# A change to a kernel

A Trainium2 kernel in raw Bass. Each change is traced through the code before it is run; then its result is given, and at the end why.

## The inputs

From the reference program:

~~~python
D_MODEL = 1024
BATCH = 1
SEQ = 128
DEPTH = 4
DEC_BATCH = 1
DEC_SEQ = 256
PAST_LEN = 128
GRID_W = 64
N_MIXERS = 3
N_GMLP_LAYERS = (DEPTH + 2) // 3
N_SSD_LAYERS = (DEPTH + 1) // 3
N_HGRN_LAYERS = DEPTH // 3
ALPHA = (2.0 * DEPTH) ** 0.25
BETA = (8.0 * DEPTH) ** -0.25
LN_EPS = 1e-5
GMLP_CHUNK = 128
GMLP_WIDTH = 2 * D_MODEL
GMLP_GROUPS = 8
GMLP_GROUP_DIM = GMLP_WIDTH // GMLP_GROUPS
SSD_INNER = 2 * D_MODEL
SSD_HEADDIM = 64
SSD_HEADS = SSD_INNER // SSD_HEADDIM
SSD_GROUPS = 4
SSD_STATE = 128
SSD_CONV = 3
SSD_CHUNK = 128
SSD_CONV_DIM = SSD_INNER + 2 * SSD_GROUPS * SSD_STATE
SSD_IN_DIM = SSD_INNER + SSD_CONV_DIM + 2 * SSD_HEADS
HGRN_HEADS = 8
HGRN_KDIM = 128
HGRN_VDIM = D_MODEL // HGRN_HEADS
HGRN_KW = HGRN_HEADS * HGRN_KDIM
HGRN_VW = HGRN_HEADS * HGRN_VDIM
HGRN_CHUNK = 64
HGRN_IN_DIM = 3 * HGRN_KW + 2 * HGRN_VW
N_EXPERTS = 16
N_EXPERT_GROUPS = 4
EXPERTS_PER_GROUP = N_EXPERTS // N_EXPERT_GROUPS
TOP_K = 2
D_EXPERT = 256
~~~

The reference program's inputs, by name, type and shape:

~~~text
x_prompt: float32 [1, 128, 1024]
x_sample: float32 [1, 256, 1024]
state_ssd: float32 [1, 1, 2, 32, 64, 128]
state_hgrn: float32 [1, 1, 2, 8, 128, 128]
c: float32 [1, 1024]
c_ctx: float32 [1024]
w_mod: float32 [4, 1024, 6144]
b_mod: float32 [4, 6144]
ln_g: float32 [4, 2, 1024]
ln_b: float32 [4, 2, 1024]
gmlp_w_in: float32 [2, 1024, 4096]
gmlp_ln_g: float32 [2, 2048]
gmlp_ln_b: float32 [2, 2048]
gmlp_w_s: float32 [2, 8, 128, 128]
gmlp_b_s: float32 [2, 8, 128]
gmlp_w_out: float32 [2, 2048, 1024]
ssd_w_in: float32 [1, 1024, 5184]
ssd_conv_w: float32 [1, 3, 3072]
ssd_conv_b: float32 [1, 3072]
ssd_dt_bias: float32 [1, 2, 32]
ssd_a_log: float32 [1, 2, 32]
ssd_d_skip: float32 [1, 32]
ssd_norm_g: float32 [1, 2048]
ssd_w_out: float32 [1, 2048, 1024]
hgrn_w_in: float32 [1, 1024, 5120]
hgrn_lb_logits: float32 [4, 2, 1024]
hgrn_norm_g: float32 [1, 128]
hgrn_w_out: float32 [1, 1024, 1024]
moe_w_router: float32 [1024, 16]
moe_b_router: float32 [16]
moe_w_gu: float32 [4, 16, 1024, 512]
moe_w_down: float32 [4, 16, 256, 1024]
~~~

## The kernel

This version passes the check below. Parts that the changes do not touch are left out, as marked.

~~~python
import math
from contextlib import ExitStack
import concourse.bass as bass
import numpy as np
from concourse import mybir
F32 = mybir.dt.float32
F32R = mybir.dt.float32r
U32 = mybir.dt.uint32
I32 = mybir.dt.int32
BF16 = mybir.dt.bfloat16
ALU = mybir.AluOpType
ACT = mybir.ActivationFunctionType
AX = mybir.AxisListType
P = 128
D = 1024
KD = D // P
LC, LS = 128, 256
T = LC + LS
NT = T // P
DEPTH = 4
ALPHA = (2.0 * DEPTH) ** 0.25
EPS = 1e-5
SEGS = ((0, 0, LC), (1, LC, T))
GW = 2 * D
NE, NG, EG = 16, 4, 4
DE = 256
SH, SP_, SG_, SN = 32, 64, 4, 128
SI = SH * SP_
SSD_IN = 2 * SI + 2 * SG_ * SN + 2 * SH
HH = 8
LEVELS = 7
BIG = 1e30
SUB = 1024
RAW = 4
RING = 8
SPL = 4
MODC = 6 * D // 256
MOD_GROUP = MODC // 6
START_MODS = 2 * MOD_GROUP
V_MODS = (0,) + (2,) * 6 + (0,)
PE_GROUPS = (1,)
# ... lines 42 to 47 stand in the diff
COL, _at = {}, 0
for _n, _w in COLS:
    COL[_n] = _at
    _at += _w
NCOL = _at
def moe_mods(l):
    n = MODC - 2 * MOD_GROUP
    return {j * STEPS // n: j for j in range(n)} if l + 1 < DEPTH else {}
def moe_order(l):
    mods, order = moe_mods(l), []
    for s in range(STEPS):
        order += [("A", s), ("B", s)] + ([("M", mods[s])] if s in mods else []) + ([("D", s - 1)] if s else [])
    return order + [("D", STEPS - 1)]
def stream_plan():
    places, rows, wide = {}, [], []
    def part(name, n, k=KD, w=False):
        for _ in range(n):
            places.setdefault(name, []).append(len(rows))
            rows.append(k)
            wide.append(w)
    for _ in range(MOD_GROUP):
        part(("mod", 0), 1, 0)
        part("mod by PE", 1, -2)
    places["mod", 0] += places["mod by PE"]
    for l in range(DEPTH):
        kind = ("gmlp", "ssd", "hgrn")[l % 3]
        outs, k = 8, 16
        if kind == "gmlp":
            for c in range(8):
                part(("mod", 0), 0 if l else V_MODS[c], 0)
                part((l, "v"), 1)
            part((l, "u"), 8)
        elif kind == "ssd":
            part((l, "dt"), 1); part((l, "xs"), 12); part((l, "z"), 8)
        else:
            part((l, "q"), 4)
            for c in range(8):
                part(("mod", l), 1 if c < MOD_GROUP else 0, 0)
                part((l, "f"), 1)
            part((l, "i"), 4); part((l, "g"), 4)
            outs, k = 4, KD
        for c in range(outs):
            for owner, _ in out_mods(l, c, outs):
                part(("mod", owner), 1, 0)
            part((l, "out"), 1, k)
        for what, _ in moe_order(l):
            part(("mod", l + 1) if what == "M" else (l, what), 1, 0 if what == "M" else -1, True)
    return places, rows, ring_slots(wide)
def ring_slots(wide):
    slots, fills, before, held, count, narrow, i = [], [], [], {}, [0] * RING, 0, 0
    for c, w in enumerate(wide):
        i = i + 1 if w and c and wide[c - 1] else 0
        s = i % RING if w else narrow % RAW
        if w and s < RAW:
            s = (narrow + s) % RAW
        if not w:
            narrow += 1
        slots.append(s)
        count[s] += 1
        fills.append(count[s])
        before.append(held.get(s) if s < RAW or i >= RING else None)
        held[s] = c
    return slots, fills, before
def out_mods(l, c, outs):
    todo = ([(l, MODC - MOD_GROUP + j) for j in range(MOD_GROUP)] if l % 3 < 2 else []) + \
           ([(l + 1, j) for j in range(MOD_GROUP)] if l + 1 < DEPTH else [])
    return todo[c * len(todo) // outs:(c + 1) * len(todo) // outs]
class Chain:
    def __init__(self, eng, sem):
        self.eng, self.sem, self.n = eng, sem, 0
    def link(self, ins):
        self.n += 1
        ins.then_inc(self.sem, 1)
        self.eng.wait_ge(self.sem, self.n)
def trunk(nc, A, O):
# ... lines 123 to 133 left out
    used = {c: n + 1 for n, c in enumerate(whole_at)}
    ctx = ExitStack()
    with ctx:
# ... lines 137 to 162 left out
        ones = fixed("ones", [P, P])
# ... lines 164 to 175 left out
        gbase = fixed("gbase", [P, NG])
        gover = fixed("gover", [P, NG])
        pcol = fixed("pcol", [P, NW])
# ... lines 179 to 201 left out
        thi = at("thi", [P, NT, D], F32R, hoff)
        tlo = at("tlo", [P, NT, D], F32R, hoff + 4 * KD * T)
        iota = ar("iota", [P, NW * P], F32, 36)
        ohi = ar("ohi", [P, NW, D], F32R, 0)
        olo = ar("olo", [P, NW, D], F32R, 24)
        spread = ar("spread", [P, NT, NW * P], F32R, 24)
        xg = ar("xg", [P, NW, KD, P], F32, 48)
        back = ar("back", [P, NW, T], F32R, 48)
        rt = ar("rt", [P, 16, NT, NE], F32, 72)
        rs = ar("rs", [P, 10, NT, NG], F32, 75)
        gone = ar("gone", [P, NT, NG], BF16, 75.5)
        gidx = ar("gidx", [P, 2], I32, 75.5625)
        slot = ar("slot", [P, NT], F32, 75.59375)
        cw8 = ar("cw8", [P, NT, 2 * EG], F32R, 75.625)
        cws = ar("cws", [P, NW, EG], F32, 75.75)
# ... lines 217 to 220 left out
        dslot = yr("dslot", [P, NT, P], F32, 7.5)
# ... lines 222 to 273 left out
        ps = ctx.enter_context(nc.psum_tensor("ps", [P, 8, 512], F32))
        def bank(b):
            return ps[:, b, 0:T]
        raw_in = [sem(f"raw_in{i}") for i in range(RING)]
        hst_out = [sem(f"hst_out{d}") for d in range(2)]
        names = """cols_in x_in consts_set hi_ready lo_ready sub_done w_sub wq_ready mac_step pe_mod_used mod_row mod_summed mod_read cond_ready
# ... lines 280 to 282 left out
            group_ready rank_done slot_ready spread_ready gid_ready cw_ready cws_done cws_ready dslot_ready srow_done srow_ready
            gather_done xg_ready moe_used sg_ready hid_ready hidt_done hidt_ready ohi_ready olo_ready back_ready moe_done
# ... lines 285 to 291 left out
        S = {n: sem(n) for n in names}
# ... lines 293 to 296 left out
        def _(sp):
# ... lines 298 to 337 left out
            for l in range(DEPTH):
# ... lines 339 to 391 left out
                for what, j in moe_order(l):
# ... lines 393 to 395 left out
                    w, e = divmod(j, EG)
                    if w >= NG and not first:
                        sp.wait_ge(S["gid_ready"], l + 1)
                        for i in range(NW - NG):
                            first[NG + i] = sp.value_load(gidx[0:1, i:i + 1], min_val=0, max_val=NE - EG)
                    one = slice(w * EG + e, w * EG + e + 1) if w < NG else bass.ds(first[w] + e, 1)
# ... lines 402 to 408 left out
        def sb(name, j=0):
            part = places[name]
            return 2 * part[j // 2] + j % 2 if j < 2 * len(part) else 2 * part[-1] + 2 + j - 2 * len(part)
# ... lines 412 to 421 left out
        def act_ssd(act, l, feed):
            for j in range(24):
# ... lines 424 to 440 left out
                act.activation(stg[:, j % 2, 1:LC + 1], ps[:, j % 4, 0:LC], ACT.Copy)
                act.activation(stg[:, j % 2, LC + 3:T + 3], ps[:, j % 4, LC:T], ACT.Copy).then_inc(S["stage_ready"], 1)
# ... lines 443 to 448 left out
            for n in range(15):
# ... lines 450 to 452 left out
                act.activation(dst, ps[:, 4 + n % 4, :], ACT.Copy).then_inc(S["xpose_read"], 1)
            for g in range(SG_):
                act.wait_ge(S["cb_done"], g + 1)
                act.activation(cb[:, :, :].rearrange("p t n -> p (t n)"), bank(6 + g % 2), ACT.Copy).then_inc(S["cb_read"], 1)
                for d in range(2):
                    act.wait_ge(S["st_done"], 4 * g + d + 1)
                    act.activation(sce[0][:, d, :, :].rearrange("p a b -> p (a b)"), ps[:, 4 + d, :], ACT.Copy).then_inc(S["stout_read"], 1)
# ... lines 460 to 480 left out
            for j in range(17):
                if j % 2 == 0 and j < 8:
                    feed(sb((l, "z"), SCAN_Z + j // 2) + 3)
                if j % 2 == 0 and 2 <= j < 10:
# ... lines 485 to 488 left out
                    act.activation(szt[:, f % 2, :], bank(f % 4), ACT.Silu).then_inc(S["z_act"], 1)
                if j:
# ... lines 491 to 495 left out
                    act.activation(syh[:, j - 1, :], sgy[:, (j - 1) % 2, :], ACT.Copy).then_inc(S["syh_ready"], 1)
            feed(sb((l, "out")) + 3)
            act.wait_ge(S["rms_done"], 16)
            act.activation(srr[:, :], bank(6), ACT.Sqrt, bias=eps[:, 0:1], scale=0.5).then_inc(S["rms_std"], 1)
# ... lines 500 to 518 left out
        def pe_ssd(pe, l, claim, release, full, by_token, out_tiles, product):
# ... lines 520 to 532 left out
            for j in range(24):
# ... lines 534 to 540 left out
                full(s, bank(j % 4), hh, hl)
                if j == 1:
# ... lines 543 to 551 left out
                    pe.matmul(ps[:, 5, 0:NT * 64], ones[:, :], dta[:, :, :].rearrange("p t h -> p (t h)"), start=True,
# ... lines 553 to 577 left out
            def z_half(f, part):
                s = sb((l, "z"), f)
                if part == 0:
                    pe.wait_ge(S["lo_ready"], nth[s] + 1)
                    claim(4 + f % 2, "gz_ready", f - f % 2 + 2)
                for k in range(4 * part, 4 * part + 4):
                    w = slice(k * P, (k + 1) * P)
                    ins = product(bank(4 + f % 2), whi[:, nth[s] % SPL, w], wlo[:, nth[s] % SPL, w], hh[:, k, :], hl[:, k, :],
                                  k == 0, k == KD - 1)
                if part:
                    ins.then_inc(S["sub_done"], 1)
            for g in range(SG_):
# ... lines 590 to 595 left out
                for j, (t, d) in enumerate(STATES):
# ... lines 597 to 631 left out
            def squares(j):
                pe.wait_ge(S["gsq_ready"], j + 1)
                pe.matmul(bank(6), mean_d[:, :], ssq[:, j % 2, :], start=(j == 0),
                          stop=(j == 15)).then_inc(S["rms_done"], 1)
            claim(6, "rms_std", 1)
            for j in range(16):
                if j % 2 == 0 and j < 8:
# ... lines 639 to 642 left out
                    full(s, bank(f % 4), hh, hl)
# ... lines 644 to 648 left out
        def dve_ssd(dve, l, link, start_residual, residual, out_chunk_mods, mod_take):
# ... lines 650 to 705 left out
            for g in range(SG_):
                if g:
                    y_out(6 * g - 1)
                for j, (t, d) in enumerate(STATES):
# ... lines 710 to 761 left out
            for m in range(KD):
                out_chunk_mods(l, m, 1)
                dve.wait_ge(S["sub_done"], nth[sb((l, "out"), 2 * m + 1)] + 1)
                link(dve.tensor_tensor(sout[:, m % 2, :], bank(m % 4), srr[:, :], ALU.mult))
# ... lines 766 to 768 left out
        def act_hgrn(act, l, feed):
# ... lines 770 to 772 left out
            for j in range(8):
# ... lines 774 to 776 left out
                act.activation(hq[:, j, :], bank(j % 4), ACT.Copy).then_inc(S["q_evac"], 1)
            for j in range(16):
# ... lines 779 to 781 left out
                act.activation(hk[:, j // 8, j % 8, :], bank(j % 4), ACT.Sigmoid).then_inc(S["f_act"], 1)
            for c in range(4):
# ... lines 784 to 786 left out
                for t in range(NT):
                    ins = act.activation(hv[:, t, c * 256:(c + 1) * 256], ps[:, 3 * (c % 2) + t, 0:256], ACT.Copy)
# ... lines 789 to 793 left out
            def head_over(h):
                act.wait_ge(S["o_done"], h + 1)
                act.activation(hq[:, h, :], bank(2), ACT.Copy)
                act.activation(hk[:, 1, h, :], bank(2), ACT.Square).then_inc(S["o_read"], 1)
# ... lines 798 to 812 left out
            def state_out(h, j):
# ... lines 814 to 816 left out
                act.activation(hsto[j][:, :], ps[:, 6 + j, 0:P], ACT.Copy).then_inc(S["stout_read"], 1)
# ... lines 818 to 823 left out
            for h in range(HH):
                more = h + 1 < HH
                for j in range(LEVELS):
# ... lines 827 to 831 left out
                    if j == 0:
                        if h:
                            act.wait_ge(S["sub_done"], nth[sb((l, "g"), h - 1)] + 1)
                            act.activation(hf[:, 0, h - 1, :], bank(GATE_BANK), ACT.Copy).then_inc(S["g_evac"], 1)
# ... lines 836 to 853 left out
            act.activation(hf[:, 0, HH - 1, :], bank(GATE_BANK), ACT.Silu).then_inc(S["hg_act"], 1)
            for d in range(2):
                act.wait_ge(hst_out[d], 16 * HH)
            for j in range(HH):
                act.wait_ge(S["hon_ready"], j + 1)
                act.activation(hoh[:, j, :], hon[:, j % 2, :], ACT.Copy).then_inc(S["hoh_ready"], 1)
# ... lines 860 to 916 left out
        def pe_hgrn(pe, l, claim, release, full, by_token, out_tiles, mod_sum, product):
            for part, n, name in (("q", 8, "q_evac"), ("f", 16, "f_act")):
                for j in range(n):
                    s = sb((l, part), j)
                    pe.wait_ge(S["lo_ready"], nth[s] + 1)
                    claim(j % 4, name, j + 1)
                    full(s, bank(j % 4), hh, hl, arrives=("hl_ready", 8 * l) if part == "q" and j == 0 else None)
                    if part == "f" and j == 2 * MOD_GROUP:
# ... lines 925 to 938 left out
            def gate_step(h, k):
# ... lines 940 to 945 left out
                ins = product(bank(GATE_BANK), whi[:, nth[s] % SPL, w], wlo[:, nth[s] % SPL, w], hh[:, k, :], hl[:, k, :], k == 0, k == KD - 1)
                if k == KD - 1:
                    ins.then_inc(S["sub_done"], 1)
            def square_sums(h):
                pe.wait_ge(S["o_read"], h + 1)
                for t in range(NT):
                    c = SUM_COL + t * HH + h
                    ins = pe.matmul(ps[:, 2, c:c + 1], hk[:, 1, h, toks(t)], ones[:, 0:1], start=True, stop=True)
# ... lines 954 to 1025 left out
        def dve_hgrn(dve, l, link, start_residual, residual, out_chunk_mods, mod_take, mod_chunk):
# ... lines 1027 to 1096 left out
            def pick(g):
# ... lines 1098 to 1100 left out
                src = bank(g % 2).rearrange("p (t n) -> p t n", t=NT)
# ... lines 1102 to 1134 left out
            for j in range(HH):
# ... lines 1136 to 1139 left out
                dve.scalar_tensor_tensor(out=hon[:, j % 2, :], in0=hq[:, j, :], scalar=c_("hng", 0), in1=bank(j % 4), op0=ALU.mult,
# ... lines 1141 to 1143 left out
            for m in range(KD):
                out_chunk_mods(l, m, 2)
                dve.wait_ge(S["sub_done"], nth[sb((l, "out"), m)] + 1)
                residual(l, m, bank(m % 4), 16)
# ... lines 1148 to 1173 left out
        @block.scalar
        def _(act):
            chain = Chain(act, S["act_step"])
            fed = [0]
            def high(n):
                s0 = order_of[n]
                split_waits(act, n)
                act.activation(split_sub(whi, s0), raw_sub(s0), ACT.Copy).then_inc(S["hi_ready"], 1)
            def feed(upto):
                first = min(upto - SPL + 1, NSUB)
                while fed[0] <= min(nth[first] + SPL - 1, nth[NSUB] - 1) and order_of[fed[0]] // 2 < first // 2 + RAW:
                    high(fed[0])
                    fed[0] += 1
            def layer_norm(q, last=False):
                for j in range(4):
                    act.wait_ge(S["diff_ready"], 4 * q + j + 1)
                    act.activation(sq[:, 2 * j:2 * j + 2, :], y[:, 2 * j:2 * j + 2, :], ACT.Square).then_inc(S["sq_ready"], 1)
                act.wait_ge(S["var_done"], q + 1)
                act.activation(std[:, :], bank(5), ACT.Sqrt, bias=eps[:, 0:1]).then_inc(S["std_ready"], 1)
                l, w = q // 2, q % 2
                for k in range(KD):
                    act.wait_ge(S["norm_ready"], 8 * q + k + 1)
                    act.activation(x[:, k, :], y[:, k, :], ACT.Identity, scale=c_("lng", (2 * l + w) * 8 + k),
                                   bias=c_("lnb", (2 * l + w) * 8 + k)).then_inc(S["x_ready"], 1)
                    if w and not last:
                        act.wait_ge(S["h32_ready"], 8 * (q + 1) + k + 1)
                        act.activation(hh[:, k, :], h32[:, k, :], ACT.Copy).then_inc(S["hh_ready"], 1)
            def gmlp(l):
                u = l // 3
                for c in range(8):
                    s = sb((l, "v"), 2 * c)
                    feed(s + 3)
                    act.wait_ge(S["sub_done"], nth[s] + 2)
                    for t in range(NT):
                        ins = act.activation(gv[:, t, c * 256:(c + 1) * 256], ps[:, 3 * (c % 2) + t, 0:256], ACT.Gelu)
                    ins.then_inc(S["v_evac"], 1)
                for t in range(NT):
                    act.wait_ge(S["gstat_done"], 3 * u + t + 1)
                    act.activation(grs[:, t, 0:1], gmv[:, t, 1:2], ACT.Sqrt, bias=eps[:, 0:1]).then_inc(S["gstd_done"], 1)
                def product_high(j):
                    act.wait_ge(S["s32_ready"], 16 * u + j + 1)
                    act.activation(gsh[:, j, :], gs32[:, j % 2, :], ACT.Copy).then_inc(S["sh_ready"], 1)
                for j in range(16):
                    s = sb((l, "u"), j)
                    feed(s + 3)
                    act.wait_ge(S["sub_done"], nth[s] + 1)
                    if j >= 4:
                        act.wait_ge(S["s32_ready"], 16 * u + j - 3)
                    act.activation(gu[:, j % 4, :], bank(j % 4), ACT.Gelu).then_inc(S["u_evac"], 1)
                    if j >= 3:
                        product_high(j - 3)
                for j in range(13, 16):
                    feed(sb((l, "out")) + 3)
                    product_high(j)
                for m in range(8):
                    feed(sb((l, "out"), 2 * m + 2) + 3)
            def experts(l):
                n0 = STEPS * l
                def tokens_high(i):
                    act.wait_ge(S["tok_done"], 6 * l + i + 1)
                    act.activation(thi[:, i % NT, (i // NT) * 512:(i // NT) * 512 + 512], ps[:, i % 4, :], ACT.Copy).then_inc(S["thi_ready"], 1)
                def hidden_over(s):
                    act.wait_ge(S["hidt_done"], n0 + s + 1)
                    if s >= 2:
                        act.wait_ge(S["moe_used"], used[places[l, "D"][s - 2]])
                    act.activation(hidt[:, s % 2, :, :].rearrange("p a n -> p (a n)"), ps[:, 2, (s % 2) * DE:(s % 2 + 1) * DE],
                                   ACT.Copy).then_inc(S["hidt_ready"], 1)
                def window_high(w):
                    act.wait_ge(S["moe_used"], used[places[l, "D"][EG * w + EG - 1]])
                    for h in range(2):
                        act.activation(ohi[:, w, 512 * h:512 * h + 512], ps[:, OUT_BANKS[w % 2][h], :], ACT.Copy).then_inc(S["ohi_ready"], 1)
                for i in range(NT):
                    tokens_high(i)
                act.wait_ge(S["router_done"], l + 1)
# ... lines 1248 to 1259 stand in the diff
                    act.wait_ge(S["moe_used"], used[places[l, "B"][s]])
# ... lines 1261 to 1266 stand in the diff
                window_high(NW - 1)
            act.wait_ge(S["cols_in"], 16)
            act.activation(cond[:, :, :].rearrange("p k c -> p (k c)"), c_("cond", 0, 16), ACT.Silu).then_inc(S["cond_ready"], 1)
            act.wait_ge(S["pe_mod_used"], MOD_GROUP)
            for h in range(2):
                ins = act.activation(mrow[0:2, 512 * h:512 * h + 512], ps[32 * h:32 * h + 2, 6, :], ACT.Copy)
            ins.then_inc(S["mod_row"], 1)
            feed(sb((0, "v")) + 1)
            for k in range(KD):
                act.wait_ge(S["h32_ready"], k + 1)
                act.activation(hh[:, k, :], h32[:, k, :], ACT.Copy).then_inc(S["hh_ready"], 1)
            feed(sb((0, "v")) + 3)
            for l in range(DEPTH):
                if l % 3 == 0:
                    gmlp(l)
                elif l % 3 == 1:
                    act_ssd(act, l, feed)
                else:
                    act_hgrn(act, l, feed)
                feed(sb((l, "A")) + 3)
                layer_norm(2 * l)
                experts(l)
                feed(end_of_experts(l) + 3)
                layer_norm(2 * l + 1, last=(2 * l + 1 == LN_LAST))
        @block.gpsimd
        def _(pool):
            chain = Chain(pool, S["pool_step"])
            fed = [0]
            def low(n):
                s0 = order_of[n]
                pool.wait_ge(S["hi_ready"], n + 1)
                pool.tensor_tensor(split_sub(wlo, s0), raw_sub(s0), split_sub(whi, s0).bitcast(F32),
                                   ALU.subtract).then_inc(S["lo_ready"], 1)
            def feed(upto):
                first = min(upto - SPL + 1, NSUB)
                while fed[0] <= min(nth[first] + SPL - 1, nth[NSUB] - 1) and order_of[fed[0]] // 2 < first // 2 + RAW:
                    low(fed[0])
                    fed[0] += 1
            def hidden_low(n):
                for k in range(KD):
                    pool.wait_ge(S["hh_ready"], 8 * n + k + 1)
                    pool.tensor_tensor(hl[:, k, :], h32[:, k, :], hh[:, k, :].bitcast(F32),
                                       ALU.subtract).then_inc(S["hl_ready"], 1)
            def gmlp(l):
                u = l // 3
                for j in range(16):
                    feed(min(sb((l, "u"), j) + 6, sb((l, "u"), 15) + 3))
                    pool.wait_ge(S["sh_ready"], 16 * u + j + 1)
                    pool.tensor_tensor(gsl[:, j, :], gs32[:, j % 2, :], gsh[:, j, :].bitcast(F32),
                                       ALU.subtract).then_inc(S["sl_ready"], 1)
            def experts(l):
                pool.wait_ge(S["sub_done"], nth[2 * places[l, "out"][-1] + 2])
                pool.iota(iota[:, :], [[1, NW * P]], base=0, channel_multiplier=0,
                          allow_small_or_imprecise_dtypes=True).then_inc(S["iota_ready"], 1)
            pool.memset(ones[:, :], 1.0)
            pool.memset(mean_d[:, :], 1.0 / D)
            pool.memset(ones_b[:, :], 1.0)
            pool.iota(gbase[:, :], [[P, NG]], base=0, channel_multiplier=0, allow_small_or_imprecise_dtypes=True)
            pool.iota(gover[:, :], [[-P, NG]], base=(NG - 1) * P, channel_multiplier=0, allow_small_or_imprecise_dtypes=True)
            pool.iota(pcol[:, :], [[P, NW]], base=0, channel_multiplier=1, allow_small_or_imprecise_dtypes=True)
            pool.memset(eps[:, :], EPS).then_inc(S["consts_set"], 1)
            feed(sb((0, "v")) + 1)
            hidden_low(0)
            feed(sb((0, "v")) + 3)
            pool.wait_ge(S["x_in"], 48)
            pool.wait_ge(S["const_in"], 16)
            pool.tensor_tensor(below[:, :], le0[:, :], ident[:, :], ALU.subtract).then_inc(S["below_set"], 1)
            for l in range(DEPTH):
                if l % 3 == 0:
                    gmlp(l)
                elif l % 3 == 1:
                    pool_ssd(pool, l, feed)
                else:
                    pool_hgrn(pool, l, feed)
# ... lines 1341 to 1346 left out
        def _(pe):
            release = {}
            def claim(b, name, value):
                if b in release:
                    pe.wait_ge(*release[b])
                release[b] = (S[name], value)
# ... lines 1353 to 1376 left out
            def mod_sum(group):
                pe.wait_ge(S["mac_step"], 16 * (group_of_mac(group) + 1))
                claim(7, "mod_read", group + 1)
                for j in range(KD):
                    for v in range(2):
                        ins = pe.matmul(ps[:, 7, 2 * j + v:2 * j + v + 1], macc[:, v, j * P:(j + 1) * P], ones[:, 0:1],
# ... lines 1383 to 1400 left out
            def mean_step(q, k):
# ... lines 1402 to 1404 left out
                ins = pe.matmul(bank(6), mean_d[:, :], y[:, k, :], start=(k == 0), stop=(k == KD - 1))
                if k == KD - 1:
                    ins.then_inc(S["mean_done"], 1)
            def variance(q):
                claim(5, "std_ready", q + 1)
                for k in range(KD):
                    pe.wait_ge(S["sq_ready"], 4 * q + k // 2 + 1)
                    ins = pe.matmul(bank(5), mean_d[:, :], sq[:, k, :], start=(k == 0), stop=(k == KD - 1))
                ins.then_inc(S["var_done"], 1)
            def out_tiles(l, rhi, rlo, halves, ready, count):
                q = 2 * l
                for m in range(KD):
                    claim(m % 4, "y_ready", 8 * q + m + 1)
                    for h in range(halves):
                        s = sb((l, "out"), halves * m + h)
                        pe.wait_ge(S["lo_ready"], nth[s] + 1)
                        full(s, bank(m % 4), rhi, rlo, 8 * h, h == 0, h == halves - 1, None if m else (ready, count + 8 * h))
                    for group in sums_after(l, m):
                        mod_sum(group)
                    if m:
                        mean_step(q, m - 1)
                mean_step(q, KD - 1)
            def gmlp(l):
                u = l // 3
                for c in range(8):
                    s = sb((l, "v"), 2 * c)
                    pe.wait_ge(S["lo_ready"], nth[s] + 2)
                    for t in range(NT):
                        claim(3 * (c % 2) + t, "v_evac", 8 * u + c + 1)
                    by_token(s, [ps[:, 3 * (c % 2) + t, 0:256] for t in range(NT)], None if c else l)
                    if l == 0 and c in (2, 4, 6):
                        mod_sum(1 + c // 2)
                def mix(j):
                    pe.wait_ge(S["v_norm"], 3 * u + 3)
                    claim(4 + j % 2, "a_ready", 16 * u + j + 1)
                    for t in range(NT):
                        ins = pe.matmul(ps[:, 4 + j % 2, t * P:(t + 1) * P], gv[:, t, j * P:(j + 1) * P], gws[:, j // 2, :],
                                        start=True, stop=True)
                    ins.then_inc(S["mix_done"], 1)
                for j in range(16):
                    s = sb((l, "u"), j)
                    pe.wait_ge(S["lo_ready"], nth[s] + 1)
                    claim(j % 4, "u_evac", 16 * u + j + 1)
                    full(s, bank(j % 4), hh, hl)
                    if j == 0:
                        pe.wait_ge(S["gmlp_in"], 32 * (u + 1))
                        for h in range(2):
                            claim(6 + h, "rows_read", 2 * u + h + 1)
                            if h:
                                pe.wait_ge(S["mod_read"], 6 * l + 5)
                            pe.matmul(ps[:, 6 + h, :], ones[:, :], gws[:, 4 * h:4 * h + 4, :],
                                      start=True, stop=True).then_inc(S["rows_done"], 1)
                    if j % 2 and j >= 3:
                        mix(j - 3)
                        mix(j - 2)
                mix(14)
                mix(15)
                pe.wait_ge(S["rows_read"], 2 * u + 2)
                out_tiles(l, gsh, gsl, 2, "sl_ready", 16 * u)
            def experts(l):
                n0, q, mods = STEPS * l, 2 * l + 1, moe_mods(l)
                for t in range(NT):
                    claim(4 + t, "route_ready", l + 1)
                def to_tokens(half):
                    for t in range(NT):
                        i = NT * half + t
                        claim(i % 4, "tlo_ready", 2 * NT * l + i + 1)
                        for k in range(4):
                            ins = pe.transpose(ps[:, i % 4, k * P:(k + 1) * P], h32[:, 4 * half + k, toks(t)], ident[:, :])
                        ins.then_inc(S["tok_done"], 1)
                if l == 0:
                    pe.wait_ge(S["router_in"], 16)
                    pe.wait_ge(S["below_set"], 1)
                for k in range(KD):
                    pe.wait_ge(S["h32_ready"], 8 * q + k + 1)
                    for t in range(NT):
                        ins = pe.matmul(ps[:, 4 + t, 0:NE], h32[:, k, toks(t)], wrt[:, k, :], start=(k == 0), stop=(k == KD - 1))
                    if k == KD - 1:
                        ins.then_inc(S["router_done"], 1)
                    if k == 4:
                        to_tokens(0)
                to_tokens(1)
                pe.wait_ge(S["group_ready"], l + 1)
                claim(4, "slot_ready", l + 1)
                for t in range(NT):
                    for u in range(t + 1):
                        pe.matmul(ps[:, 4, 4 * t:4 * t + 4], (below if u == t else ones_b)[:, :], gone[:, u, :], start=(u == 0), stop=(u == t))
                for u in range(NT):
                    ins = pe.matmul(ps[:, 4, 12:16], ones_b[:, :], gone[:, u, :], start=(u == 0), stop=(u == NT - 1))
# ... lines 1494 to 1518 stand in the diff
                def hidden_over(s):
                    pe.wait_ge(S["hid_ready"], n0 + s + 1)
                    if s == 0:
                        claim(2, "hidt_ready", n0 + STEPS)
                    elif s >= 2:
                        pe.wait_ge(S["hidt_ready"], n0 + s - 1)
                    for i in range(2):
                        ins = pe.transpose(ps[:, 2, (s % 2) * DE + i * P:(s % 2) * DE + (i + 1) * P], hid[:, s % 2, i * P:(i + 1) * P], ident[:, :])
                    ins.then_inc(S["hidt_done"], 1)
                def gate_up(s):
                    w, e = divmod(s, EG)
                    claim(s % 2, "hid_ready", n0 + s + 1)
                    for k in range(KD):
                        what = "AB"[k // 4]
                        if k % 4 == 0:
                            chunk_in(pe, places[l, what][s])
                        ins = pe.matmul(ps[:, s % 2, :], xg[:, w, k, :], whole(what, s, 4)[:, k % 4, :], start=(k == 0), stop=(k == KD - 1))
                        if k % 4 == 3:
                            ins.then_inc(S["moe_used"], 1)
                        if s and k == 5:
                            hidden_over(s - 1)
                def down(s):
                    w, e = divmod(s, EG)
                    chunk_in(pe, places[l, "D"][s])
                    pe.wait_ge(S["hidt_ready"], n0 + s + 1)
                    if e == 0:
                        for h in range(2):
                            claim(OUT_BANKS[w % 2][h], "olo_ready", 2 * (NW * l + w) + h + 1)
                    for k in range(2):
                        for h in range(2):
# ... lines 1549 to 1562 stand in the diff
                for m in range(KD):
                    claim(m % 3, "y_ready", 8 * q + m + 1)
                    for w in range(NW):
                        if m == 0:
                            pe.wait_ge(S["olo_ready"], 2 * (NW * l + w + 1))
                        pe.matmul(bank(m % 3), ohi[:, w, m * P:(m + 1) * P], back[:, w, :], start=(w == 0), stop=False)
                        ins = pe.matmul(bank(m % 3), olo[:, w, m * P:(m + 1) * P], back[:, w, :], start=False, stop=(w == NW - 1))
                    ins.then_inc(S["moe_done"], 1)
                    if m:
                        mean_step(q, m - 1)
                mean_step(q, KD - 1)
            pe.wait_ge(S["consts_set"], 1)
            pe.wait_ge(S["cond_ready"], 1)
            claim(6, "mod_row", 1)
            for j in range(MOD_GROUP):
                mod_product(0, MOD_GROUP + j, 6)
            pe.wait_ge(S["x_in"], 48)
            mod_sum(0)
            mod_turn(1)
            for l in range(DEPTH):
                if l % 3 == 0:
                    gmlp(l)
                elif l % 3 == 1:
                    pe_ssd(pe, l, claim, release, full, by_token, out_tiles, product)
                else:
                    pe_hgrn(pe, l, claim, release, full, by_token, out_tiles, mod_sum, product)
                variance(2 * l)
                experts(l)
                variance(2 * l + 1)
        @block.vector
        def _(dve):
            chain = Chain(dve, S["dve_step"])
            link = chain.link
            def mod_chunk(m):
                q, steps = m % MOD_GROUP, 4 * (MOD_GROUP * group_of_mac(m // MOD_GROUP) + m % MOD_GROUP)
                c = mod_at[steps // 4]
                chunk_in(dve, c)
                w = ring[:, slot_of[c], :].rearrange("p (k n) -> p k n", k=2)
                if m == 0:
                    dve.wait_ge(S["cond_ready"], 1)
                elif q == 0:
                    dve.wait_ge(S["mod_summed"], m // MOD_GROUP)
                for k in range(2):
                    for v in range(2):
                        by = cond[:, 2 * q + k, v:v + 1]
                        if q == 0 and k == 0:
                            ins = dve.tensor_scalar(macc[:, v, :], w[:, k, :], by, None, ALU.mult)
                        else:
                            dve.wait_ge(S["mac_step"], steps + 2 * k + v - 1)
                            ins = dve.scalar_tensor_tensor(out=macc[:, v, :], in0=w[:, k, :], scalar=by, in1=macc[:, v, :],
                                                           op0=ALU.mult, op1=ALU.add)
                        ins.then_inc(S["mac_step"], 1)
            def mod_take(group):
                l, g = divmod(group, 6)
                dve.wait_ge(S["mod_summed"], group + 1)
                dve.tensor_tensor(mods[:, l % 2, 8 * g:8 * g + 8, :], ps[:, 7, 0:16].rearrange("p (j c) -> p j c", c=2),
                                  c_("bmod", 48 * l + 8 * g, 8).unsqueeze(2).to_broadcast([P, 8, 2]), ALU.add).then_inc(S["mod_read"], 1)
            def out_chunk_mods(l, m, tiles):
                if m % tiles == 0:
                    for owner, q in out_mods(l, m // tiles, KD // tiles):
                        mod_chunk(MODC * owner + q)
            def prepare_scale(l, which):
                par, sc, sh = (l % 2, 32, 24) if which == 0 else ((l + 1) % 2, 8, 0)
                dve.wait_ge(S["mod_read"], 6 * l + 5 + (6 if which else 0))
                g = c_("lng", (2 * l + which) * 8, 8).unsqueeze(2).to_broadcast([P, KD, 2])
                b = c_("lnb", (2 * l + which) * 8, 8).unsqueeze(2).to_broadcast([P, KD, 2])
                link(dve.tensor_scalar(cmod[:, 0, :, :], mods[:, par, sc:sc + 8, :], 1.0, None, ALU.add))
                link(dve.tensor_tensor(cmod[:, 1, :, :], cmod[:, 0, :, :], b, ALU.mult))
                link(dve.tensor_tensor(cmod[:, 1, :, :], cmod[:, 1, :, :], mods[:, par, sh:sh + 8, :], ALU.add))
                link(dve.tensor_tensor(cmod[:, 0, :, :], cmod[:, 0, :, :], g, ALU.mult))
            def modulate(src, k):
                for c, a, b in SEGS:
                    ins = dve.tensor_scalar(h32[:, k, a:b], src[:, k, a:b], cmod[:, 0, k, c:c + 1], cmod[:, 1, k, c:c + 1],
                                            ALU.mult, ALU.add)
                ins.then_inc(S["h32_ready"], 1)
            def layer_norm(q, last=False):
# ... lines 1639 to 1642 left out
                for j in range(4):
                    dve.tensor_tensor(y[:, 2 * j:2 * j + 2, :], y[:, 2 * j:2 * j + 2, :],
                                      bank(6).unsqueeze(1).to_broadcast([P, 2, T]), ALU.subtract).then_inc(S["diff_ready"], 1)
# ... lines 1646 to 1661 left out
            def gmlp(l):
# ... lines 1663 to 1684 left out
                for j in range(16):
# ... lines 1686 to 1689 left out
                    dve.scalar_tensor_tensor(out=gat[:, :].rearrange("p (t n) -> p t n", t=NT),
                                             in0=bank(4 + j % 2).rearrange("p (t n) -> p t n", t=NT),
# ... lines 1692 to 1701 left out
                for m in range(KD):
                    out_chunk_mods(l, m, 1)
                    dve.wait_ge(S["sub_done"], nth[sb((l, "out"), 2 * m + 1)] + 1)
                    residual(l, m, bank(m % 4), 16)
                    for group in sums_after(l, m):
                        mod_take(group)
            def route(l):
                v = lambda n: rt[:, n, :, :]
                g4 = lambda n: rt[:, n, :, 0:NG]
                one = lambda n: rt[:, n, :, 0]
                flat = lambda n: rt[:, n, :, :].rearrange("p t (g e) -> p (t g) e", e=EG)
# ... lines 1713 to 1718 left out
                link(dve.tensor_reduce(rt[:, 4, :, 0:NG], pairs.rearrange("p (t g) e -> p t g e", g=NG), AX.X, ALU.max))
# ... lines 1720 to 1726 left out
                first_max(g4(4), 5, "gkey", NG, g4(6))
# ... lines 1728 to 1733 left out
                rank = ps[:, 4, 0:NT * NG].rearrange("p (t g) -> p t g", g=NG)
                link(dve.tensor_scalar(row(0), ps[:, 4, 12:16], float(P), None, ALU.is_gt))
                link(dve.scalar_tensor_tensor(out=row(0), in0=ps[:, 4, 12:16], scalar=2.0 * P, in1=row(0), op0=ALU.is_gt, op1=ALU.add))
                link(dve.tensor_tensor_scan(row(1), ones[:, 0:NG], row(0), 0.0, ALU.mult, ALU.add))
                link(dve.tensor_tensor(row(2), row(1), row(0), ALU.subtract))
                link(dve.scalar_tensor_tensor(out=row(2), in0=row(2), scalar=float(P), in1=gover[:, :], op0=ALU.mult, op1=ALU.add))
                link(dve.scalar_tensor_tensor(out=sv(3), in0=rank, scalar=P - 0.5, in1=row(2).unsqueeze(1).to_broadcast([P, NT, NG]),
                                              op0=ALU.is_gt, op1=ALU.mult))
                link(dve.tensor_tensor(sv(3), sv(3), rank, ALU.add))
                link(dve.tensor_tensor(sv(3), sv(3), gbase[:, :].unsqueeze(1).to_broadcast([P, NT, NG]), ALU.add))
# ... lines 1744 to 1747 left out
                for t in range(NT):
                    dve.tensor_scalar(spread[:, t, :], iota[:, :], slot[:, t:t + 1], None, ALU.is_equal).then_inc(S["spread_ready"], 1)
                dve.wait_ge(S["x_ready"], 8 * (2 * l + 2))
                dve.tensor_tensor(dslot[:, :, :], ident[:, :].unsqueeze(1).to_broadcast([P, NT, P]),
                                  slot[:, :].unsqueeze(2).to_broadcast([P, NT, P]), ALU.mult).then_inc(S["dslot_ready"], 1)
                for i in range(NW - NG):
                    link(dve.tensor_scalar(rs[:, 4, i, :], row(1), float(i), None, ALU.is_le))
                link(dve.tensor_reduce(rs[:, 5, 0, 0:2], rs[:, 4, 0:2, :], AX.X, ALU.add))
                dve.tensor_scalar(gidx[:, :], rs[:, 5, 0, 0:2], NG - 1.0, float(EG), ALU.min, ALU.mult).then_inc(S["gid_ready"], 1)
                ing = g4(6).unsqueeze(3).to_broadcast([P, NT, NG, EG])
                e4 = lambda n: rt[:, n, :, :].rearrange("p t (g e) -> p t g e", e=EG)
                link(dve.tensor_tensor(e4(7), e4(1), ing, ALU.mult))
                link(dve.tensor_scalar(g4(8), g4(6), -1.0, BIG, ALU.add, ALU.mult))
                link(dve.tensor_tensor(e4(7), e4(7), g4(8).unsqueeze(3).to_broadcast([P, NT, NG, EG]), ALU.add))
# ... lines 1762 to 1769 left out
                link(dve.tensor_reduce(sv(6), rt[:, 12, :, :].rearrange("p t (g e) -> p t e g", e=EG), AX.X, ALU.add))
                link(dve.tensor_copy(cw8[:, :, 0:EG], sv(6)))
                dve.tensor_tensor(cw8[:, :, EG:2 * EG], sv(6), cw8[:, :, 0:EG].bitcast(F32), ALU.subtract).then_inc(S["cw_ready"], 1)
            def tokens_low(l, i):
                dve.wait_ge(S["thi_ready"], 2 * NT * l + i + 1)
                a = slice((i // NT) * 512, (i // NT) * 512 + 512)
                dve.tensor_tensor(tlo[:, i % NT, a], ps[:, i % 4, :], thi[:, i % NT, a].bitcast(F32), ALU.subtract).then_inc(S["tlo_ready"], 1)
            def experts(l):
# ... lines 1778 to 1782 left out
                dve.wait_ge(S["cws_done"], l + 1)
                dve.tensor_reduce(cws[:, :, :], ps[:, 5, 0:2 * EG * NW].rearrange("p (w h e) -> p w e h", h=2, e=EG), AX.X,
                                  ALU.add).then_inc(S["cws_ready"], 1)
                dve.wait_ge(S["srow_done"], l + 1)
                dve.tensor_copy(srow[:, :], bank(6)).then_inc(S["srow_ready"], 1)
                dve.wait_ge(S["cws_ready"], l + 1)
                def window_low(w):
                    for h in range(2):
                        dve.wait_ge(S["ohi_ready"], 2 * (NW * l + w) + h + 1)
                        dve.tensor_tensor(olo[:, w, 512 * h:512 * h + 512], ps[:, OUT_BANKS[w % 2][h], :],
                                          ohi[:, w, 512 * h:512 * h + 512].bitcast(F32), ALU.subtract).then_inc(S["olo_ready"], 1)
                for s in range(STEPS):
                    w, e = divmod(s, EG)
# ... lines 1796 to 1806 left out
                    if 3 * EG + 2 <= s < 3 * EG + 2 + NW:
                        i = s - 3 * EG - 2
                        if i == 0:
                            dve.wait_ge(S["srow_ready"], l + 1)
                            dve.wait_ge(S["moe_used"], used[places[l, "B"][3 * EG - 1]])
# ... lines 1812 to 1815 left out
                window_low(NW - 1)
                dve.wait_ge(S["moe_used"], used[places[l, "D"][STEPS - 1]])
                start_residual(2 * l + 1)
                for m in range(KD):
                    dve.wait_ge(S["moe_done"], 8 * l + m + 1)
                    residual(l, m, bank(m % 3), 40)
# ... lines 1822 to 1865 left out
def kernel(**inputs):
# ... lines 1867 to 1871 left out
    gkey = np.arange(NG, 0, -1, dtype=np.float32)
# ... lines 1873 to 1905 left out
~~~

## The check

Each version is built for the chip and then run in the instruction-level simulator with its race detector on. The run must end, and the outputs must be finite and agree with the reference within bounds. A version can fail by a data race, a semaphore race, a deadlock, NaN or inf, wrong values, a read of memory that it has not written, or a refusal by the build. The simulator fills memory that was never written with NaN and refuses most reads of bytes that still belong to an earlier tile.

## Change 1, to the kernel above

~~~diff
--- before.py
+++ after.py
@@ -42,6 +42,7 @@
 EARLY = 3
 NW = 6
 STEPS = NW * EG
+FIRST_W = 2
 COLS = [("bmod", DEPTH * 48), ("lng", DEPTH * 16), ("lnb", DEPTH * 16), ("glng", 32), ("glnb", 32),
         ("convw", 72), ("convb", 24), ("dskip", 16), ("sng", 16), ("lbl", 64), ("hng", 1), ("cond", 16),
         ("dtb", 64), ("alog", 64), ("brout", 16), ("gkey", NG), ("ekey", NE)]
@@ -1248,12 +1249,11 @@
                 act.activation(rt[:, 0, :, :], ps[:, 4:4 + NT, 0:NE], ACT.Sigmoid).then_inc(S["route_ready"], 1)
                 for i in range(NT, 2 * NT):
                     tokens_high(i)
+                def gathered(k, a, b, at_bank, n):
+                    act.wait_ge(S["gather_done"], 16 * l + n + 1)
+                    act.activation(xg[:, a:b, k, :], ps[:, at_bank, 0:(b - a) * P].rearrange("p (w n) -> p w n", n=P), ACT.Copy).then_inc(S["xg_ready"], 1)
                 for k in range(KD):
-                    act.wait_ge(S["gather_done"], 16 * l + 2 * k + 1)
-                    act.activation(xg[:, 0:NG, k, :], ps[:, 2 * (k % 2), :].rearrange("p (w n) -> p w n", n=P), ACT.Copy).then_inc(S["xg_ready"], 1)
-                    act.wait_ge(S["gather_done"], 16 * l + 2 * k + 2)
-                    act.activation(xg[:, NG:NW, k, :], ps[:, 2 * (k % 2) + 1, 0:(NW - NG) * P].rearrange("p (w n) -> p w n", n=P),
-                                   ACT.Copy).then_inc(S["xg_ready"], 1)
+                    gathered(k, 0, FIRST_W, k % 4, k)
                 for s in range(STEPS):
                     if s:
                         hidden_over(s - 1)
@@ -1261,6 +1261,9 @@
                     if s >= 2:
                         act.wait_ge(S["hid_ready"], n0 + s - 1)
                     act.activation(sg[:, s % 2, :], ps[:, s % 2, 0:DE], ACT.Silu).then_inc(S["sg_ready"], 1)
+                    if s < KD // 2:
+                        for k in (2 * s, 2 * s + 1):
+                            gathered(k, FIRST_W, NW, (6, 3)[k % 2], KD + k)
                     if s and s % EG == 0:
                         window_high(s // EG - 1)
                 hidden_over(STEPS - 1)
@@ -1494,25 +1497,26 @@
                 ins.then_inc(S["rank_done"], 1)
                 pe.wait_ge(S["tlo_ready"], 2 * NT * (l + 1))
                 pe.wait_ge(S["spread_ready"], NT * (l + 1))
+                def gather(k, a, b, at_bank, n):
+                    claim(at_bank, "xg_ready", 16 * l + n + 1)
+                    for t in range(NT):
+                        pe.matmul(ps[:, at_bank, 0:b - a], thi[:, t, k * P:(k + 1) * P], spread[:, t, a:b], start=(t == 0), stop=False)
+                        ins = pe.matmul(ps[:, at_bank, 0:b - a], tlo[:, t, k * P:(k + 1) * P], spread[:, t, a:b], start=False,
+                                        stop=(t == NT - 1))
+                    ins.then_inc(S["gather_done"], 1)
                 for k in range(KD):
-                    for part, (a, b) in enumerate(((0, NG * P), (NG * P, NW * P))):
-                        at_bank = 2 * (k % 2) + part
-                        claim(at_bank, "xg_ready", 16 * l + 2 * k + part + 1)
+                    gather(k, 0, FIRST_W * P, k % 4, k)
+                def slot_weights():
+                    pe.wait_ge(S["cw_ready"], l + 1)
+                    claim(5, "cws_ready", l + 1)
+                    for w in range(NW):
                         for t in range(NT):
-                            pe.matmul(ps[:, at_bank, 0:b - a], thi[:, t, k * P:(k + 1) * P], spread[:, t, a:b], start=(t == 0), stop=False)
-                            ins = pe.matmul(ps[:, at_bank, 0:b - a], tlo[:, t, k * P:(k + 1) * P], spread[:, t, a:b], start=False,
+                            ins = pe.matmul(ps[:, 5, 2 * EG * w:2 * EG * (w + 1)], spread[:, t, w * P:(w + 1) * P], cw8[:, t, :], start=(t == 0),
                                             stop=(t == NT - 1))
-                        ins.then_inc(S["gather_done"], 1)
-                pe.wait_ge(S["cw_ready"], l + 1)
-                claim(5, "cws_ready", l + 1)
-                for w in range(NW):
-                    for t in range(NT):
-                        ins = pe.matmul(ps[:, 5, 2 * EG * w:2 * EG * (w + 1)], spread[:, t, w * P:(w + 1) * P], cw8[:, t, :], start=(t == 0),
-                                        stop=(t == NT - 1))
-                ins.then_inc(S["cws_done"], 1)
-                pe.wait_ge(S["dslot_ready"], l + 1)
-                claim(6, "srow_ready", l + 1)
-                pe.matmul(bank(6), ones[:, :], dslot[:, :, :].rearrange("p t n -> p (t n)"), start=True, stop=True).then_inc(S["srow_done"], 1)
+                    ins.then_inc(S["cws_done"], 1)
+                    pe.wait_ge(S["dslot_ready"], l + 1)
+                    claim(6, "srow_ready", l + 1)
+                    pe.matmul(bank(6), ones[:, :], dslot[:, :, :].rearrange("p t n -> p (t n)"), start=True, stop=True).then_inc(S["srow_done"], 1)
                 def whole(what, s, k):
                     c = places[l, what][s]
                     return ring[:, slot_of[c], :].rearrange("p (k n) -> p k n", k=k)
@@ -1549,14 +1553,20 @@
                             ins = pe.matmul(ps[:, OUT_BANKS[w % 2][h], :], hidt[:, s % 2, k, :], whole("D", s, 2)[:, k, 512 * h:512 * h + 512],
                                             start=(e == 0 and k == 0), stop=(e == EG - 1 and k == 1))
                     ins.then_inc(S["moe_used"], 1)
-                pe.wait_ge(S["xg_ready"], 16 * (l + 1))
-                pe.wait_ge(S["cws_ready"], l + 1)
+                pe.wait_ge(S["xg_ready"], 16 * l + KD)
                 for s in range(STEPS):
+                    if s == FIRST_W * EG:
+                        pe.wait_ge(S["xg_ready"], 16 * (l + 1))
                     gate_up(s)
+                    if s == 0:
+                        slot_weights()
                     if s:
                         down(s - 1)
                         if s - 1 in mods and mods[s - 1] % MOD_GROUP == MOD_GROUP - 1:
                             mod_sum(6 * (l + 1) + 1 + mods[s - 1] // MOD_GROUP)
+                    if s < KD // 2:
+                        for k in (2 * s, 2 * s + 1):
+                            gather(k, FIRST_W * P, NW * P, (6, 3)[k % 2], KD + k)
                 hidden_over(STEPS - 1)
                 down(STEPS - 1)
                 pe.wait_ge(S["back_ready"], NW * (l + 1))
~~~

### Trace

1. Hunks in order.
 - `FIRST_W = 2` is a new constant.
 - ACT: 16 evacuations before the step loop become 8, `gathered(k, 0, FIRST_W, k % 4, k)`, from banks 0 to 3 into xg windows 0 and 1.
 - ACT: steps 0 to 3 each gain two evacuations of windows 2 to 5, from banks 6 and 3.
 - PE: `gather` replaces the inline loop. `slot_weights` wraps the bank 5 weight product (cws) and the bank 6 slot row (srow).
 - PE: the wait before the loop drops to `16 * l + KD`, the `cws_ready` wait goes, step 8 waits for `16 * (l + 1)`, `slot_weights` runs after `gate_up(0)`, and two gathers end each of steps 0 to 3.

2. Shapes. The first part has b - a = 256, so it writes `ps[:, bank, 0:256]`; ACT views that as (w=2, n=128) into `xg[:, 0:2, k, :]`, 2x128. The second part is columns 256:768, 512 fp32, one full 2 KiB bank, into `xg[:, 2:6, k, :]`, 4x128. The Trainium skill (PSUM page) allows 512 fp32 per matmul output. Operands are the same thi, tlo and spread, and ACT may read PSUM and write SBUF. Windows 0 to 5 are covered once for each k.

3. Counts for l = 0. The first part has n = 0..7 and the second n = 8..15. PE issues k = 0..7, then (0,1), (2,3), (4,5), (6,7) at the ends of steps 0..3. ACT waits `gather_done` 1..8, then 9,10 after Silu 0, up to 15,16 after Silu 3: the same order. `xg_ready` reaches 8, then 16; layer 1 starts at 16. Each semaphore has one incrementing engine, so no wait can be met by the wrong increment.

4. Does early gate_up read unwritten xg? `gate_up(s)` reads `xg[:, w, k, :]` with w = s // 4. Steps 0 to 7 use windows 0 and 1, all written by `xg_ready` 8, which the line before the loop waits for. Step 8 is window 2, and `if s == FIRST_W * EG` waits for 16. Both ranges are covered by exactly the needed count.

5. Banks in the first part. Token transposes leave banks 0..3 released on `tlo_ready`, and the claims at k = 0..3 wait on those. k = 4 claims bank 0 and waits `xg_ready` 1; k = 7 claims bank 3 and waits 4. `gate_up(0)` claims bank 0 with release value 5, `gate_up(1)` bank 1 with 6, `hidden_over(0)` bank 2 with 7. Bank 3 then carries release 8, which `gather(1, ...)` of the second part waits for. The old layout is not assumed anywhere in these lines.

6. Banks 5 and 6. The router claims 4, 5 and 6 with `route_ready`. `slot_weights` claims 5 (waits route_ready, releases on cws_ready) and 6 (releases on srow_ready). `gather(0)` of the second part claims 6 and so waits `srow_ready`, which follows DVE's copy of `bank(6)`. gather(2) claims 6 and waits `xg_ready` 9. The removed PE wait on `cws_ready` guarded bank 5: the next writer there goes through claim, and DVE itself consumes cws behind its own `cws_ready` wait.

7. Is there a cycle at step 0? DVE now stands at `dve.wait_ge(S["cws_done"], l + 1)` until PE passes gate_up(0). gate_up(0) needs bank 0, the first two weight chunks and `xg_ready` 8; none needs DVE's step loop, and hidden_over is skipped for s = 0. PE then does cws and srow; DVE reduces, copies, and raises srow_ready; PE gathers 0 and 1. ACT has done Silu 0 on `moe_used` and then evacuates them. No printed wait points backward.

8. Step 1: PE gate_up(1) at k = 5 needs `hid_ready` 1, which needs DVE after `sg_ready` 1; ACT raised that before its gathered calls. ACT's hidden_over(0) waits `hidt_done` 1, issued in that same gate_up. down(0) then gets `hidt_ready` 1, and gathers 2 and 3 follow. ACT's Silu 1 waits for B[1], which is before down(0) in PE order. Step 3: down(2) needs hidt_ready 3, which ACT raises at the top of its step 3, before waiting for gather_done 15. The chain advances.

9. Does down take banks 6 and 3 while gathers still use them? `OUT_BANKS` is defined in lines left out. down(0) runs in PE step 1, so if window 0 held bank 6 or 3, gather(2) would wait for an olo_ready far ahead. Printed code limits the choice: banks 0, 1 and 2 belong to gate_up and hidden_over, and `mod_sum` claims bank 7 among the steps. Four output banks therefore come from 3, 4, 5, 6. The pair `(6, 3)` in the change fits window parity 1, with 4 and 5 for parity 0. Then window 1 first claims in down(4), run in PE step 5, behind the last gathers of step 3, and waits xg_ready 15 and 16. The printed lines show no conflict, though this one assignment stays unseen.

10. With 4 and 5 for window 0, down(0) claims 4 behind slot_ready and 5 behind cws_ready. The cws groups in bank 5 are closed by then, so a fresh `start=True` clears nothing still accumulating.

11. Longer lifetimes: spread. It sits at arena 24 KiB, 3*768*4 = 9 KiB, ending at 33; `olo` at 24 uses 4 KiB per window, so windows 0 to 2 overlap it. Last spread read: gather 7 in PE step 3. olo window 0 is written after `ohi_ready`, which ACT raises after `moe_used` of D[3], a matmul of PE step 4. The Trainium skill (TensorE page) states that matmuls start and complete in program order, so the gathers are done.

12. xg against back. xg occupies 48 to 72 KiB; back is 6*384*4 = 9 KiB, 48 to 57, over windows 0, 1 and part of 2. DVE writes back from s = 14 after `moe_used` of B[11], so step 11's reads, and the step 8 wait on all 16 evacuations, are past. rt starts at 72, clear of xg.

13. dslot is now read while ACT may already write `sg`. It lies at 7.5 KiB of the `yr` region; sg's placement is left out. sg, hid and hidt at 2 KiB each plus srow at 1.5 KiB fill exactly 7.5 KiB, consistent with dslot lying after them. DVE's hid comes after its srow_done wait in any case.

14. thi and tlo live to step 3. They sit at hoff. The printed writers of hh and hl are layer_norm's ACT copy, behind h32_ready of the next norm, and Pool's hidden_low, behind hh_ready; both come after moe_done. Nothing printed overwrites them early.

15. Chunk order: `moe_used` is still raised A0, B0, A1, B1, D0, so the `used` values hold; gathers and slot_weights raise nothing on it.

16. Weighing: no certain fault was found. The riskiest new access is the gather into banks 6 and 3 among the steps, guarded by `claim(at_bank, "xg_ready", 16 * l + n + 1)`; the residual risk is the unseen OUT_BANKS order, which would show as a deadlock, with sg over dslot a lesser one. The forecast is a pass.

Verdict before the run: it passes the check (chance of passing: 87 in 100).

### Result

The version passed the check. It also gave the right result on a Trainium2 chip.

## Why change 1 passed

A near version deadlocked:

~~~text
DeadlockException: Deadlock detected!
simulate(): machine quiescent with 18 timeline(s) still parked — deadlock:
  core 0 I-17527: parked on SemWait { wait: SyncWait { sync_type: semaphore, id: 121, ant_name: Some("mod_summed"), wait_mode: sem_ge_imm, wait_value: Some(8), wait_reg: None }, receive_overhead_ns: 7 }
  core 0 I-2164: parked on SemWait { wait: SyncWait { sync_type: semaphore, id: 171, ant_name: Some("hidt_done"), wait_mode: sem_ge_imm, wait_value: Some(8), wait_reg: None }, receive_overhead_ns: 4 }
[cut]
~~~

From that version to this one:

~~~diff
--- before.py
+++ after.py
@@ -1563,9 +1563,9 @@
                     if s:
                         down(s - 1)
+                        if s - 1 in mods and mods[s - 1] % MOD_GROUP == MOD_GROUP - 1:
+                            mod_sum(6 * (l + 1) + 1 + mods[s - 1] // MOD_GROUP)
                     if s < KD // 2:
                         for k in (2 * s, 2 * s + 1):
                             gather(k, FIRST_W * P, NW * P, (6, 3)[k % 2], KD + k)
-                        if s - 1 in mods and mods[s - 1] % MOD_GROUP == MOD_GROUP - 1:
-                            mod_sum(6 * (l + 1) + 1 + mods[s - 1] // MOD_GROUP)
                 hidden_over(STEPS - 1)
                 down(STEPS - 1)
~~~

The deciding rule comes from the code: `mod_sum` must run once for each completed group of layer l + 1, at whatever expert step completes it. MODC is 24 and MOD_GROUP is 4, so `moe_mods` spreads 16 chunks over 24 steps. Chunks j = 3, 7, 11 and 15, which end groups, fall at steps 4, 10, 16 and 22. PE tests `s - 1`, so the calls come at s = 5, 11, 17 and 23. The passing version keeps the test under `if s:`, beside `down(s - 1)`, where all four are reached.

The near version had it inside `if s < KD // 2:`, true only for s = 0 to 3, so none of the four calls ran. The first missing one for l = 0 is `mod_sum(7)`. The message shows a wait for `mod_summed` 8. That value is asked for by `mod_take(7)` and by `mod_chunk(32)`; likely DVE stands at one of them and raises no further `hid_ready`. The wait for `hidt_done` 8 matches ACT's `hidden_over(7)`.

In the passing version the late gathers are held by `claim(at_bank, "xg_ready", 16 * l + n + 1)`, and window 2 by the wait for `16 * (l + 1)` at step 8.

The trace in hindsight. The forecast was right. Steps 3 to 8 carried it: the counts, bank claims and step 0 order recount correctly. The trace met `mod_sum` only in step 9, as a user of bank 7, and never tested which steps reach it, the place where the near version broke.

Step 9 is false in one detail: "if window 0 held bank 6 or 3, gather(2) would wait". `gather(2)` claims bank 6; for bank 3 it would be `gather(3)`. Step 14 is incomplete where it says of the printed writers of `hh` and `hl` that "both come after moe_done": the start-up code also prints an ACT copy into `hh` and the call `hidden_low(0)`, before any `moe_done`. Both come before the first layer's experts, so the conclusion of step 14 does not change.

Step 9's `OUT_BANKS`, step 13's place of `sg` and step 14's `hoff` rested on left-out lines. The simulator pass settles that no deadlock or reported race follows from them there; the stated correct result on a chip is separate evidence, and neither shows the actual placements.

To carry over. When a new conditional block is put into a step loop beside an existing conditional call, list the step numbers at which that call must fire and check that its nesting still reaches each of them.
